# A change to a kernel

A Trainium2 kernel in raw Bass. Each change is traced through the code before it is run; then its result is given, and at the end why.

## The inputs

From the reference program:

~~~python
D_MODEL = 1024
BATCH = 1
SEQ = 256
DEPTH = 2
GRID_W = 64
CTX_LEN = 256
D_FF = ((8 * D_MODEL // 3 + 255) // 256) * 256
HALF_STEP = 0.5
N_MOD = 9
RMS_EPS = 1e-6
NEG_INF = -1e30
CONV_CH = D_MODEL // 4
CONV_K = 3
POOL_CH = D_MODEL // 4
POOL_WINDOWS = (2, 4, 8, 16)
POOL_GROUP = POOL_CH // 4
NA_HEAD_DIM = 64
NA_CH = D_MODEL // 2
NA_HEADS = NA_CH // NA_HEAD_DIM
NA_KH_MAX = 8
NA_KW = 16
NA_QC = 16
NA_KB = NA_QC + NA_KW - 1
D_MIX = CONV_CH + POOL_CH + NA_CH
OFF_B = CONV_CH
OFF_C = 2 * CONV_CH
OFF_P = 3 * CONV_CH
OFF_Q = 3 * CONV_CH + POOL_CH
OFF_K = OFF_Q + NA_CH
OFF_V = OFF_K + NA_CH
D_IN = OFF_V + NA_CH
HEAD_DIM = 64
SWA_Q_HEADS = 8
SWA_KV_HEADS = 2
SWA_WINDOW = 128
SB_HEADS = 8
SB_Q_BLOCK = 128
MOBA_HEADS = 8
MOBA_BLOCK = 256
MOBA_TOPK = 3
MOBA_Q_CHUNK = 16
BRANCH_WIDTH = 512
N_BRANCHES = 3
D_FF_2 = 2816
CONV_WIDTH = 3
ROPE_THETA = 10000.0
D_IN_2 = sum(IN_SIZES)
_drawn_inputs = setup_inputs
def setup_inputs(seed=0):
    out = dict(first_inputs(seed))
    for name, value in second_inputs(seed + 1).items():
        if name != "x":
            out[name + "_2"] = value
    return out
def setup_inputs(seed=0):
    import zlib
    import numpy as np
    out = dict(_drawn_inputs(seed))
    spreads = {}
    factors = {'b_mod': 2.696,
     'norm_g': 3.592,
     'rpb': 8.0,
     'norm_mix_2': 3.762,
     'sinks_2': 7.261,
     'norm_ffn_2': 2.798,
     'conv_b_2': 5.707,
     'norm_final_2': 2.822}
    for name, (base, spread) in spreads.items():
        noise = np.random.default_rng([zlib.crc32(name.encode()), seed]).standard_normal(out[name].shape)
        drawn = base * np.exp(spread * noise) if base else spread * noise
        out[name] = __import__('jax').numpy.asarray(drawn.astype(out[name].dtype))
    for name, factor in factors.items():
        out[name] = (out[name] * factor).astype(out[name].dtype)
    return out
~~~

## The kernel

This version passes the check below. Parts that the changes do not touch are left out, as marked.

~~~python
import concourse.bass as bass
from concourse import mybir
from contextlib import ExitStack
import numpy as np
F32 = mybir.dt.float32
F32R = mybir.dt.float32r
ALU = mybir.AluOpType
ACT = mybir.ActivationFunctionType
AX = mybir.AxisListType
P = 128
D = 1024
KD = D // P
S = 256
DEPTH = 2
DFF = 2816
FT = DFF // P
# ... lines 17 to 19 left out
HD = 64
SCALE = HD ** -0.5
N_IN = 20
N_QKV = 30
N_GATE = 24
SWA_TILES = 6
# ... lines 26 to 29 left out
SLOTS = 4
AHEAD = 3
ROLL = 15 * 31
QUAD = 512
START_QUADS = 4
FINAL_TURNS = {3: (0,), 4: (1, 2), 5: (3,), 6: (4,), 7: (5,)}
FIRST_QUADS = (2, 3, 0, 1)
LAYER_QUADS = 9 * D // QUAD
def constant_table():
# ... lines 39 to 57 stand in the diff
    past = np.where(row[:, None] < row[None, :], 0.0, NEG)
    parts["m_past"] = np.concatenate([past, np.zeros((P, P)), past], 1)
    qcol, kcol = row % 64, np.arange(64)
    start = np.clip(qcol - 8, 0, 48)[:, None]
    ok = (kcol[None, :] >= start) & (kcol[None, :] < start + 16)
    parts["m_near"] = np.where(ok, 3.0e38, NEG)
    t = np.arange(S)
    cnt = np.zeros((P, 2, S))
    for g, w in enumerate((2, 4, 8, 16)):
        lo, hi = np.clip(t - w // 2, 0, S), np.clip(t + w - w // 2, 0, S)
        cnt[HD * (g % 2):HD * (g % 2) + HD, g // 2, :] = 1.0 / (hi - lo).astype(np.float32)
    parts["inv_count"] = cnt.reshape(P, 2 * S)
    at, cols = 0, {}
    for name, a in parts.items():
        cols[name] = (at, at + a.shape[1])
        at += a.shape[1]
    return np.concatenate([a.astype(np.float32) for a in parts.values()], 1), cols
CONSTS, CONST_COLS = constant_table()
FIRST_COLS = CONST_COLS["ident"][1]
# ... lines 77 to 83 left out
def build_program(nc, x, c, ctx, c_ctx, w_mod, b_mod, norm_g, ffn_w_in, ffn_w_out, w_in, conv_w, pool_w,
                  pool_scale, rpb, w_out, final_g, norm_mix_2, w_in_2, b_gate_2, sinks_2, w_branch_2,
                  w_out_2, norm_ffn_2, w_up_2, conv_w_2, conv_b_2, w_down_2, norm_final_2, consts, out):
    K = 1024
    base = 17 * K
    region = {}
    at = base
    for name, size in (("x", 16 * K), ("h", 32 * K), ("g", 40 * K), ("raw", 16 * K), ("hi", 16 * K), ("lo", 16 * K),
                       ("mod", 16 * K), ("bias", 12 * K), ("vt", 9 * K + 256), ("scr", 16 * K)):
        region[name] = at
        at += size
    top = [at]
    def fixed(name, shape, dt, offset):
        return nc.alloc_sbuf_tensor_at(name, shape, dt, offset=offset)
# ... lines 98 to 106 left out
    U = fixed("U", [P, N_IN, 512], F32, region["g"])
# ... lines 108 to 116 left out
    mod_rows = fixed("mod_rows", [P, QUAD], F32, region["mod"] + 4 * K)
    quad_acc = fixed("quad_acc", [P, 2, QUAD], F32, region["mod"] + 4 * K)
    quad_ring = [fixed("quad_ring0", [P, 4, QUAD], F32, region["vt"]), fixed("quad_ring1", [P, 4, QUAD], F32, region["mod"] + 8 * K)]
    quad_first = [fixed("quad_first0", [P, KD, QUAD], F32, region["h"]), fixed("quad_first1", [P, KD, QUAD], F32, region["h"] + 16 * K),
                  fixed("quad_first2", [P, KD, QUAD], F32, region["g"] + 24 * K)]
    X2 = fixed("X2", [P, KD, S], F32, region["x"] + 24 * K)
    gates = fixed("gates", [P, N_GATE, S], F32, region["x"])
    H2_hi = fixed("H2_hi", [P, KD, S], F32R, region["x"] + 32 * K)
    H2_lo = fixed("H2_lo", [P, KD, S], F32R, region["x"] + 40 * K)
    U2 = fixed("U2", [P, N_QKV, S], F32, region["g"])
    merged = fixed("merged", [P, KD, S], F32, region["g"] + 30 * K)
    T2 = fixed("T2", [P, KD, S], F32, region["g"] + 30 * K)
    T_half = [fixed("T_half0", [P, KD, S], F32, region["g"] + 32 * K), fixed("T_half1", [P, KD, S], F32, region["g"] + 8 * K)]
    XG_hi = fixed("XG_hi", [P, KD, S], F32R, region["mod"])
    XG_lo = fixed("XG_lo", [P, KD, S], F32R, region["mod"] + 8 * K)
    spread_copy = fixed("spread_copy", [P, S], F32, region["bias"] + 10 * K)
    G2_hi = fixed("G2_hi", [P, 8, S], F32R, region["g"])
    G2_lo = fixed("G2_lo", [P, 8, S], F32R, region["g"] + 8 * K)
    O_hi = fixed("O_hi", [P, 12, S], F32R, region["mod"])
    O_lo = fixed("O_lo", [P, 12, S], F32R, region["mod"] + 12 * K)
    tokens_out = fixed("tokens_out", [P, 2, D], F32, region["g"] + 16 * K)
# ... lines 138 to 142 left out
    probs_t = fixed("probs_t", [P, 2, 2, 512], F32, region["scr"] + 8 * K)
    sil = fixed("sil", [P, 2, 512], F32, region["scr"])
    g32 = fixed("g32", [P, 2, 512], F32, region["scr"] + 4 * K)
    sq = fixed("sq", [P, 2, 512], F32, region["scr"] + 8 * K)
    sq_sum = fixed("sq_sum", [P, 512], F32, region["scr"] + 12 * K)
    rstd_diag = fixed("rstd_diag", [P, 4, P], F32, region["scr"] + 14 * K)
    sb_z = fixed("sb_z", [P, 4, 2, 384], F32, region["scr"])
# ... lines 150 to 156 stand in the diff
    eps2 = small("eps2", [P, 1])
    gain2 = small("gain2", [P, KD])
    rstd_tok = small("rstd_tok", [P, 4])
    warm = small("warm", [P, 5 + 8 * DEPTH])
    modv = small("modv", [P, 6, 3, KD, 2])
# ... lines 162 to 198 left out
            r += n
    first_pieces = sum(1 for piece in row_pieces if piece[1] == 0)
    def vec(name, index, n=1):
        i = vec_at[name] + index
        return vecs[:, bass.ds(i, n)] if not isinstance(i, int) else vecs[:, i:i + n]
# ... lines 204 to 210 stand in the diff
    STATS = [bank[4], bank[6]]
    MISC, OUT = bank[2], bank[3]
    score2, turn2 = psum[:, 4:6, :], psum[:, 6:8, :]
    BIAS_BANKS = (3, 6, 7)
    def sem(name):
        return nc.alloc_semaphore(name)
    raw_in = [sem(f"raw_in{slot}") for slot in range(SLOTS)]
# ... lines 218 to 228 left out
    acc_free = sem("acc_free")
# ... lines 230 to 273 left out
    misc_read = sem("misc_read")
# ... lines 275 to 290 left out
    sb_scaled = sem("sb_scaled")
    sb_soft = sem("sb_soft")
    sb_diff = sem("sb_diff")
    sb_log = sem("sb_log")
    sb_weight = sem("sb_weight")
# ... lines 296 to 302 stand in the diff
    k_swap_done = sem("k_swap_done")
    merge_step = sem("merge_step")
    final_mul = sem("final_mul")
    final_gain = sem("final_gain")
    final_t = sem("final_t")
# ... lines 308 to 317 left out
        ph = Phase(kind, n, k, width, source, units[0], **more)
        ph.g0 = hidden[0]
        ph.gm0 = hidden[0] - GLU_TILES
        ph.h0 = splits[0] - KD
# ... lines 322 to 327 left out
        before = [p for what, p in plan if what == "gemm"][-1:]
        ph.pend = before[0].quad0 + before[0].n // 4 - 1 if before and before[0].quads else None
# ... lines 330 to 406 left out
        for third, tiles in enumerate(THIRDS):
# ... lines 408 to 414 left out
    for layer in range(DEPTH):
# ... lines 416 to 435 left out
        tiles = (16, 17, 18, 19, 6, 7, 0, 1, 4, 5, 2, 3)
        fill = gemm("fill", 12, KD, width, tile_source(w_in[layer], tiles), moving="h", dst="U", tiles=tiles,
                    widths=(512,) * 4 + (width,) * 8)
        mixed = dict(layer=layer, streams=1 if last else 2, fill=fill)
        plan.append(("mixers", mixed))
        attend = dict(block=1, layer=layer, streams=1 if last else 2, fill=fill, mixed=mixed)
# ... lines 442 to 448 left out
    for layer in range(DEPTH):
        norm("double" if layer == 0 else "plain", gain=("norm_mix", layer * KD))
        gemm("store", SWA_TILES, KD, S, plain_source(w_in_2[layer]), moving="h", dst="U2", f0=0)
        fill = gemm("fill", N_QKV - SWA_TILES + N_GATE, KD, S, plain_source(w_in_2[layer], SWA_TILES * P), moving="h", dst="U2",
                    tiles=tuple(range(SWA_TILES, N_QKV + N_GATE)), widths=(S,) * (N_QKV - SWA_TILES + N_GATE), layer=layer)
        plan.append(("attend", dict(block=2, layer=layer, streams=1, fill=fill)))
# ... lines 455 to 459 left out
             norm_next=n_norm[0])
        norm("plain", gain=("norm_ffn", layer * KD))
        ffn(S, w_up_2[layer], w_down_2[layer], None, True, conv_layer=layer)
    norm("final", gain=("norm_final", 0))
    total = units[0]
    assert quads[0] == DEPTH * LAYER_QUADS
    counts = dict(job=0, masked=0, swa=0, inv=0, pv=0, out=0, vt=0, misc=0, sb=0, rope=0, bias=0)
    all_jobs = []
    def value_step(j, region):
        counts["pv"] += 1
        j["pv"], j["region"], j["out_free"] = counts["pv"], region, counts["out"]
    def out_step(j):
        counts["out"] += 1
        j["out"] = counts["out"]
    def new_job(what, pair, qt, layer):
        swa = what == "swa"
        counts["masked"] += what != "ctx"
        counts["swa"] += swa
        counts["inv"] += 2 if swa else 1
        n = counts["job"]
        counts["job"] += 1
        return dict(n=n, what=what, pair=pair, qt=qt, layer=layer, c0=4 * (n % 4), masked=counts["masked"],
                    swa=counts["swa"], inv=counts["inv"], first=False)
    def add_job(at, j, start, weights, turn, values):
        at(start, "scores", j)
        at(start + weights, "weights", j)
        at(start + turn, "turn", j)
        at(start + values, "values", j)
        if j["what"] != "near" or j["qt"] == 1:
            at(start + values, "out", j)
    IN_TICK = ("values", "sb_values", "weights", "turn", "scores", "sb_scores", "sb_log", "sb_remain", "out", "sb_out",
               "rope_add", "swap", "rope", "turn_v", "bias", "conv_in", "conv_out", "sigmoid", "unit")
    def ordered(ticks):
        return [item for tick in sorted(ticks) for item in sorted(ticks[tick], key=lambda item: IN_TICK.index(item[0]))]
    def block1_items(at_):
        two, layer = at_["streams"] == 2, at_["layer"]
        ticks = {}
        def at(tick, what, arg):
            ticks.setdefault(tick, []).append((what, arg))
        tick = 0
        last_of = {}
        for q in range(at_["fill"].n):
            parts = at_["fill"].more["widths"][q] // S
            for part in range(parts):
                at(tick, "unit", (q, part, parts))
                tick += 1
            last_of[at_["fill"].more["tiles"][q]] = tick - 1
        end = tick
        for j in range(6):
            at(j // 3, "bias", j)
        for j in range(4):
            at(3 + 2 * j, "turn_v", j)
# ... lines 512 to 516 left out
        for m, j in enumerate(jobs):
            if two:
                add_job(at, j, 2 * m, 1, 3, 4)
            else:
                late = m < 7
                add_job(at, j, 2 + 12 * m // 7, 1, 2 + late, 3 + late)
        items = ordered(ticks)
        last_turn = max(i for i, item in enumerate(items) if item[0] == "turn")
        last_value = max(i for i, item in enumerate(items) if item[0] == "values")
        tail = items[last_turn + 1:last_value]
        steps = [("mix_step", k) for k in Y_ORDER]
        items = items[:last_turn] + [("conv_in", None), ("conv_out", None)] + steps[0:1] + [items[last_turn]] + steps[1:2] + \
            [("pooled", None)] + tail + items[last_value:] + steps[2:]
        at_["jobs"] = jobs
        return items
    def block2_items(at_):
        layer = at_["layer"]
        ticks = {}
        def at(tick, what, arg):
# ... lines 536 to 547 stand in the diff
        for m, j in enumerate(jobs):
            add_job(at, j, 3 + 2 * m, 1, 3, 4)
        sb = []
        for pair in range(4):
            z = dict(pair=pair, n=counts["sb"], first=pair == 0)
            counts["sb"] += 1
            sb.append(z)
            at(13 + pair, "sb_scores", z)
            at(17, "sb_log", z)
            at(19 + pair, "sb_remain", z)
            at(21 + pair, "sb_values", z)
            at(21 + pair, "sb_out", z)
        moba = [new_job("moba", pair, 0, layer) for pair in range(4)]
        for m, j in enumerate(moba):
            j["first"] = m == 0
            add_job(at, j, 25 + 4 * m, 2, 3, 4)
        for i, tick in enumerate((42, 44, 48)):
            at(tick, "sigmoid", i)
        at_["jobs"], at_["sb"] = jobs + moba, sb
        return ordered(ticks)
    for kind, ph in plan:
        if kind != "attend":
            continue
        ph["bias0"] = counts["bias"]
        if ph["block"] == 1:
            counts["bias"] += 6
            ph["items"] = block1_items(ph)
        else:
            ph["items"] = block2_items(ph)
        done, seen = [], []
        ph["vt_at"], ph["misc_at"], ph["rope_at"] = {}, {}, {}
        ph["pv0"] = counts["pv"]
        for what, arg in ph["items"]:
# ... lines 581 to 591 left out
                out_step(arg)
            elif what == "scores":
                seen.append(arg["n"])
            elif what == "turn_v":
                ph["vt_at"][arg], ph["misc_at"]["v", arg] = counts["vt"], counts["misc"]
# ... lines 597 to 606 stand in the diff
            all_jobs.append(j)
            j["free_t"] = all_jobs[j["n"] - 2]["pv"] if j["n"] > 1 else 0
        if ph["block"] == 2:
            for z in ph["sb"]:
                z["log0"] = 3 * ph["sb"][0]["n"]
# ... lines 612 to 619 left out
    for kind, ph in plan:
        if kind == "gemm" and ph.kind == "branch":
            ph.more["outs"] = outs
        elif kind == "mixers":
# ... lines 624 to 631 left out
            ph["unit_of"] = {f: ph["fill"].start + q + 1 for q, f in enumerate(ph["fill"].more["tiles"])}
# ... lines 633 to 640 left out
    def stored(at_, tile):
        ph = at_["fill"]
        tiles = ph.more["tiles"]
        return ph.start + (tiles.index(tile) + 1 if tile in tiles else 0)
# ... lines 645 to 647 left out
        what, hp = j["what"], j["pair"]
# ... lines 649 to 691 left out
    def at_least(eng, semaphore, value):
        if isinstance(value, int) and value <= 0:
            return
        eng.wait_ge(semaphore, value)
# ... lines 696 to 699 left out
        if ph.kind in ("glu",) or (m == "h" and ph.more.get("dst") == "U"):
# ... lines 701 to 711 left out
    def _(sp):
# ... lines 713 to 724 left out
        def load(ph, i, u):
            t = ph.start + u + ph.stride * i
            slot = (ph.start + u) % SLOTS
# ... lines 728 to 730 left out
            sp.dma_start(raw[:, slot, 0:kk * cc].rearrange("p (k c) -> p k c", c=cc), weights).then_inc(raw_in[slot], 16)
# ... lines 732 to 738 left out
        for kind, ph in plan:
# ... lines 740 to 767 left out
    def _(act):
        def split_ahead(ph, u, i):
            t = ph.start + u + AHEAD + ph.stride * i
            slot = (ph.start + u + AHEAD) % SLOTS
            if isinstance(t, int) and t >= total:
                return
            act.wait_ge(raw_in[slot], 16 * ((ph.start + u + AHEAD) // SLOTS + 1) + 16 // SLOTS * ph.stride * i)
            at_least(act, acc_done, t - 3)
            act.activation(w_hi[:, slot, :], raw[:, slot, :], ACT.Copy).then_inc(hi_done, 1)
# ... lines 777 to 817 left out
        def high_half(nm, s, k):
            seg = nm["seg"]
            act.wait_ge(n_mul, nm["a0"] + KD * s + k + 1)
            act.activation(H_hi[:, k, s * S:s * S + S], nm["tile"][:, k, :], ACT.Identity,
                           bias=modv[:, seg, 0, k, s:s + 1]).then_inc(h_hi_done, 1)
# ... lines 823 to 846 left out
        def act_gemm(ph):
# ... lines 848 to 865 left out
            def step(i, first, last, n_units=ph.stride):
                for u in range(n_units):
# ... lines 868 to 887 left out
                    elif k == "conv_glu":
# ... lines 889 to 907 left out
                        act.activation(dst[:, u % 2, 0:S], bank[b][:, 0:S], ACT.Identity,
                                       scale=vec("conv_w_2", (layer * 3 + 2) * 2 * FT + f),
                                       bias=vec("conv_b_2", layer * 2 * FT + f)).then_inc(conv0_done, 1)
# ... lines 911 to 940 left out
        def act_norm_stats(nm):
# ... lines 942 to 945 left out
            if nm["kind"] == "first":
                act.wait_ge(tok_sq, 3)
                act.wait_ge(stat_done, 1)
                act.activation(rstd_tok[:, 0:4], row_sum[:, 0:4], ACT.Sqrt, scale=1.0 / D, bias=eps[:, 0:1]).then_inc(rms_done, 1)
# ... lines 950 to 959 left out
        def act_norm(nm):
# ... lines 961 to 976 left out
            if nm["kind"] == "first":
# ... lines 978 to 980 left out
                for k in range(KD):
                    act.wait_ge(n_mul, nm["a0"] + k + 1)
                    for s in range(2):
                        ins = act.activation(H_hi[:, k, s * S:s * S + S], T1[:, k, s * S:s * S + S], ACT.Identity,
                                             bias=modv[:, 0, 0, k, s:s + 1])
# ... lines 986 to 1013 left out
        def act_unit(at_, q, part, parts):
# ... lines 1015 to 1017 left out
            if part == parts - 1:
                f = ph.more["tiles"][q]
# ... lines 1020 to 1024 left out
                elif f < N_QKV:
                    act.activation(U2[:, f, :], src, ACT.Copy).then_inc(acc_free, 1)
                else:
                    act.activation(gates[:, f - N_QKV, :], src, ACT.Identity,
                                   bias=vec("b_gate", at_["layer"] * N_GATE + f - N_QKV)).then_inc(acc_free, 1)
# ... lines 1030 to 1062 left out
        def act_sb_log(z):
            j = z["pair"]
            act.wait_ge(sb_log, z["log0"] + 8 + j)
            act.activation(sb_e[j][:, :, :], sb_e[j][:, :, :], ACT.Ln, bias=ones[:, 0:1]).then_inc(sb_log, 1)
# ... lines 1067 to 1070 left out
        def act_sigmoid(at_, i):
            ph = at_["fill"]
            act.wait_ge(acc_free, ph.start + N_QKV - SWA_TILES + 8 * i + 8)
# ... lines 1074 to 1094 left out
        for kind, ph in plan:
# ... lines 1096 to 1106 left out
    def _(dve):
        def split_ahead(ph, u, i):
            t = ph.start + u + AHEAD + ph.stride * i
            slot = (ph.start + u + AHEAD) % SLOTS
# ... lines 1111 to 1128 left out
        def dve_gains():
            dve.wait_ge(init_copy, n_row_tiles)
            dve.tensor_tensor(gain2[:, :], vec("final_g", 0, KD), vec("norm_mix", 0, KD), ALU.mult).then_inc(gain_done, 1)
# ... lines 1132 to 1135 left out
        def quad_sums(q, to=None):
# ... lines 1137 to 1140 left out
            dve.tensor_reduce(dst, src, AX.X, ALU.add).then_inc(quad_summed, 1)
# ... lines 1142 to 1162 left out
        def quad_fold(q):
# ... lines 1164 to 1168 left out
            dve.tensor_tensor(quad_cols[0:64, 2, :], quad_cols[0:64, 0, :], quad_cols[0:64, 1, :], ALU.add).then_inc(quad_folded, 1)
# ... lines 1170 to 1250 left out
        def spread_raw(ph, u):
# ... lines 1252 to 1254 left out
            dve.tensor_tensor(o, o, spread_copy[:, :], ALU.mult).then_inc(rs_done, 1)
# ... lines 1256 to 1263 left out
        def evict_half(ph, nm, s, u):
# ... lines 1265 to 1270 left out
            dve.scalar_tensor_tensor(X[:, f, cols], o[:, cols], modv[:, ph.more["seg"], 2, f, s:s + 1], X[:, f, cols],
                                     ALU.mult, ALU.add).then_inc(half_free if s == 0 else acc_free, 1)
# ... lines 1273 to 1280 left out
        def scale_half(nm, s, k):
# ... lines 1282 to 1287 left out
            dve.scalar_tensor_tensor(nm["tile"][:, k, :], X[:, k, s * S:s * S + S], modv[:, seg, 1, k, s:s + 1], STATS[s][:, 0:S],
                                     ALU.mult, ALU.mult).then_inc(n_mul, 1)
        def low_half(nm, s, k):
            cols = slice(s * S, s * S + S)
            dve.wait_ge(h_hi_done, nm["h0"] + KD * s + k + 1)
            dve.scalar_tensor_tensor(H_lo[:, k, cols], nm["tile"][:, k, :], modv[:, nm["seg"], 0, k, s:s + 1],
                                     H_hi[:, k, cols].bitcast(F32), ALU.add, ALU.subtract).then_inc(h_lo_done, 1)
# ... lines 1295 to 1324 left out
        def scaled_raw(ph, u):
            t = ph.start + u
            dve.wait_ge(acc_done, t + 1)
            dve.tensor_tensor(U2[:, ph.more["f0"] + u, :], bank[t % 4][:, 0:S], spread_copy[:, :], ALU.mult).then_inc(acc_free, 1)
        def dve_gemm(ph):
# ... lines 1330 to 1339 left out
            def step(i, first, last, n_units=ph.stride):
# ... lines 1341 to 1343 left out
                for u in range(n_units):
# ... lines 1345 to 1356 left out
                    if k == "glu":
                        if v >= 2:
# ... lines 1359 to 1362 left out
                            dve.tensor_tensor(g32[:, v - 2, 0:width], bank[b][:, 0:width], sil[:, v - 2, 0:width],
                                              ALU.mult).then_inc(acc_free, 2)
                    elif k == "conv_glu":
# ... lines 1366 to 1372 left out
                        dve.scalar_tensor_tensor(dst[:, 1:S], bank[b][:, 0:S - 1],
                                                 vec("conv_w_2", (layer * 3 + 1) * 2 * FT + f), dst[:, 1:S],
                                                 ALU.mult, ALU.add).then_inc(conv1_done, 1)
                        dve.wait_ge(conv1_done, m + 1)
                        dve.scalar_tensor_tensor(dst[:, 2:S], bank[b][:, 0:S - 2],
                                                 vec("conv_w_2", layer * 3 * 2 * FT + f), dst[:, 2:S],
                                                 ALU.mult, ALU.add).then_inc(acc_free, 1)
# ... lines 1380 to 1384 left out
                    elif k == "residual":
                        f = 4 * i + u
                        dve.wait_ge(acc_done, t + 1)
                        if ph.more["seg"] is None:
                            dve.tensor_tensor(X2[:, f, :], bank[b][:, 0:S], X2[:, f, :], ALU.add).then_inc(acc_free, 1)
# ... lines 1390 to 1409 left out
                    elif k == "branch":
# ... lines 1411 to 1415 left out
                        if i == 0:
                            dve.tensor_tensor(m, bank[b][:, :], g, ALU.mult).then_inc(acc_free, 1)
                        else:
                            dve.tensor_tensor(tmp, bank[b][:, :], g, ALU.mult).then_inc(acc_free, 1)
                            dve.wait_ge(acc_free, t + 1)
                            dve.tensor_tensor(m, m, tmp, ALU.add).then_inc(merge_step, 1)
# ... lines 1422 to 1437 left out
        def dve_norm_stats(nm):
# ... lines 1439 to 1445 left out
            if nm["kind"] == "double":
                dve.wait_ge(stat_done, nm["set0"] + 1)
                dve.tensor_scalar(rstd_tok[:, 2:4], STAT[:, 0:2], EPS, None, ALU.mult).then_inc(rstd_done, 1)
                dve.wait_ge(rstd_done, nm["root0"] + 1)
                dve.tensor_tensor(rstd_tok[:, 2:4], rstd_tok[:, 2:4], STAT[:, 2:4], ALU.add).then_inc(stat_mixed, 1)
# ... lines 1451 to 1458 left out
        def dve_norm(nm):
# ... lines 1460 to 1474 left out
            if kind == "final":
                dve.wait_ge(rstd_done, nm["root0"] + 1)
                for fh in range(2):
                    dve.wait_ge(final_t, 2)
                    dve.tensor_scalar(tokens_out[:, 0, fh * 512:fh * 512 + 512], bank[4 + fh][:, :], rstd_tok[:, 0:1], None,
                                      ALU.mult).then_inc(final_copy, 1)
                return
            dve.wait_ge(rstd_spread, nm["set0"] + 1)
            if kind == "mod":
                dve.wait_ge(mod_ready, 2 * nm["seg"] + 1)
                seg = nm["seg"]
                for k in range(KD + 2):
                    if k < KD:
                        dve.scalar_tensor_tensor(T1[:, k, 0:S], X[:, k, 0:S], modv[:, seg, 1, k, 0:1], STAT[:, 0:S],
                                                 ALU.mult, ALU.mult).then_inc(n_mul, 1)
                    if k >= 2:
                        dve.wait_ge(h_hi_done, nm["h0"] + k - 1)
                        dve.scalar_tensor_tensor(H_lo[:, k - 2, 0:S], T1[:, k - 2, 0:S], modv[:, seg, 0, k - 2, 0:1],
                                                 H_hi[:, k - 2, 0:S].bitcast(F32), ALU.add, ALU.subtract).then_inc(h_lo_done, 1)
            else:
                dve.tensor_copy(spread_copy[:, :], spread_of(nm)).then_inc(rs_copied, 1)
                for k in range(KD):
# ... lines 1497 to 1505 left out
                    dve.scalar_tensor_tensor(T2[:, k, :], src, gain_of(nm, k), spread_of(nm), ALU.mult, ALU.mult).then_inc(n_mul, 1)
        def dve_renorm():
            for k in range(KD):
                dve.scalar_tensor_tensor(X2[:, k, :], X[:, k, 0:S], vec("final_g", k), STAT[:, 0:S],
                                         ALU.mult, ALU.mult).then_inc(final_mul, 1)
        def dve_conv_in(mx):
# ... lines 1512 to 1514 left out
            dve.tensor_tensor(U[:, 0:2, 0:w], U[:, 4:6, 0:w], U[:, 0:2, 0:w], ALU.mult).then_inc(mix_dve, 1)
            for j in range(2):
# ... lines 1517 to 1519 left out
                dve.scalar_tensor_tensor(y[:, :, 1:S], z[:, :, 0:S - 1], vec("conv_w", layer * 6 + j), y[:, :, 1:S],
                                         ALU.mult, ALU.add).then_inc(mix_dve, 1)
                dve.wait_ge(mix_dve, d0 + 2 * j + 2)
                dve.scalar_tensor_tensor(y[:, :, 0:S - 1], z[:, :, 1:S], vec("conv_w", layer * 6 + 4 + j), y[:, :, 0:S - 1],
                                         ALU.mult, ALU.add).then_inc(mix_dve, 1)
        def dve_conv_out(mx):
# ... lines 1526 to 1529 left out
            dve.tensor_tensor(y, y, U[:, 2:4, 0:w], ALU.mult).then_inc(mix_dve, 1)
# ... lines 1531 to 1541 left out
        def dve_bias(at_, j):
            near = table("m_near").unsqueeze(1).to_broadcast([P, 8, 64])
# ... lines 1544 to 1546 left out
                              ALU.min).then_inc(bias_done, 1)
        def dve_turn_v(at_, j):
            w = P * (4 if at_["block"] == 1 else 2 * len(vt_tiles(at_, j)))
            dve.wait_ge(vt_t, at_["vt_at"][j] + 1)
            dve.tensor_copy(vt[:, vt_col(at_, j):vt_col(at_, j) + w], MISC[:, 0:w]).then_inc(misc_read, 1)
# ... lines 1552 to 1566 stand in the diff
            dve.tensor_copy(k_swap[HD:P, :], U2[0:HD, 4, :]).then_inc(k_swap_done, 1)
            if at_["layer"] == 0:
                dve.wait_ge(s_small, 16 + 64 * DEPTH)
                dve.tensor_scalar(sink[:, :], sink[:, :], -1.0, None, ALU.mult).then_inc(sink_neg, 1)
                dve.wait_ge(sink_neg, 1)
        def dve_scores(at_, j):
            n, c0, what, pair = j["n"], j["c0"], j["what"], j["pair"]
            dve.wait_ge(sc_done, n + 1)
            if what == "near":
# ... lines 1576 to 1578 left out
                dve.tensor_tensor(score2[:, :, 0:S], score2[:, :, 0:S],
                                  bias_t[:, 2 * pair:2 * pair + 2, rr:rr + 4, :].rearrange("p h r k -> p h (r k)"),
                                  ALU.add).then_inc(mask_done, 1)
# ... lines 1582 to 1586 left out
            else:
                mask = table("m_band" if what == "swa" else "m_causal").unsqueeze(1).to_broadcast([P, 2, 384])
                dve.scalar_tensor_tensor(score2[:, :, 0:384], score2[:, :, 0:384], SCALE, mask, ALU.mult, ALU.add) \
# ... lines 1590 to 1654 left out
        def dve_attend(at_):
            for what, arg in at_["items"]:
                if what == "unit":
                    q, part, parts = arg
# ... lines 1659 to 1690 left out
        for kind, ph in plan:
# ... lines 1692 to 1707 left out
    def _(pool):
# ... lines 1709 to 1714 left out
        def pool_w_load(layer):
            for g in range(4):
                lo = HD * (g % 2)
                pool.dma_start(pool_bd[lo:lo + HD, g // 2, lo:lo + HD], pool_w[layer, g]).then_inc(s_small, 16)
# ... lines 1719 to 1725 left out
        def square_sum(r, width):
            nm = norms[r]
            at_least(pool, stat_done, nm["set0"])
            for k in range(1, KD - 1):
# ... lines 1730 to 1732 left out
                pool.tensor_tensor(sq_sum[:, 0:width], sq[:, 0, 0:width] if k == 1 else sq_sum[:, 0:width],
                                   sq[:, k % 2, 0:width], ALU.add).then_inc(sq_added, 1)
        def square_sum_halves(nm):
# ... lines 1736 to 1742 left out
            for s in range(2):
                cols = slice(s * S, s * S + S)
                for k in range(4, KD - 1):
                    pool.wait_ge(sq_done, nm["sq0"] + 4 * s + k + 1)
                    pool.wait_ge(sq_added, nm["add0"] + 3 * s + k - 1)
                    pool.tensor_tensor(sq_sum[:, cols], sq_sum[:, cols], sq[:, k % 2, cols], ALU.add).then_inc(sq_added, 1)
# ... lines 1749 to 1772 left out
        def pool_mixers(mx):
# ... lines 1774 to 1781 left out
            for s in range(streams):
# ... lines 1783 to 1786 left out
                ic = table("inv_count").rearrange("p (j t) -> p j t", t=S)
                src, dst = pool_a, pool_b
                for g, (left, right, lo_, hi_) in enumerate(((1, 0, 1, 280), (1, 1, 2, 279), (2, 2, 4, 277), (4, 4, 8, 272))):
                    step(pool.tensor_tensor(dst[:, :, lo_:hi_], src[:, :, lo_ - left:hi_ - left],
                                           src[:, :, lo_ + right:hi_ + right], ALU.add))
                    rows_ = slice(HD * (g % 2), HD * (g % 2) + HD)
                    step(pool.tensor_tensor(pool_c[rows_, s, g // 2, :], dst[rows_, g // 2, pad:pad + S], ic[rows_, g // 2, :],
                                           ALU.mult))
# ... lines 1795 to 1805 stand in the diff
                pool.wait_ge(mod_ready, 1)
                pool_w_load(0)
                bias_load(0)
            elif kind in ("plain", "double"):
                for k in range(KD):
                    pool.wait_ge(h_hi_done, nm["h0"] + k + 1)
                    pool.tensor_tensor(H2_lo[:, k, :], T2[:, k, :], H2_hi[:, k, :].bitcast(F32), ALU.subtract).then_inc(h_lo_done, 1)
        for kind, ph in plan:
            if kind == "gemm" and ph.kind != "fill":
# ... lines 1815 to 1819 left out
            elif kind == "attend":
                if ph["block"] == 1:
                    if ph["layer"] + 1 < DEPTH:
                        pool.wait_ge(max_done, ph["jobs"][-1]["n"] + 1)
                        pool.wait_ge(mix_pe, 4)
# ... lines 1825 to 1833 stand in the diff
            used = min(P, n_rows - tile * P)
            if tile >= 2:
                pe.wait_ge(init_copy, tile - 1)
            pe.transpose(bank[4 + tile % 2][:, 0:used], rows_in[0:used, tile, :], ident[0:used, 0:used]).then_inc(init_t, 1)
        def pe_tokens():
# ... lines 1839 to 1841 left out
            for q in range(8):
# ... lines 1843 to 1846 left out
                for f in range(4):
                    ins = pe.transpose(bank[q % 4][:, f * P:f * P + P], tokens_in[:, tb, (4 * h + f) * P:(4 * h + f) * P + P], ident)
# ... lines 1849 to 1854 left out
        def pe_quad(q, half, weights):
            at_least(pe, quad_rows, q)
# ... lines 1857 to 2170 left out
        def pe_unit(at_, q, part, parts):
            ph = at_["fill"]
# ... lines 2173 to 2178 left out
            for k in range(KD // parts * part, KD // parts * (part + 1)):
# ... lines 2180 to 2184 left out
            if part == parts - 1:
                ins.then_inc(acc_done, 1)
        def pe_bias(at_, j):
            if j == 0:
                pe.wait_ge(s_tables, 16)
                pe.wait_ge(s_bias, 16 * 16 * (at_["layer"] + 1))
                pe.wait_ge(acc_free, at_["fill"].start)
# ... lines 2192 to 2194 left out
            pe.matmul(bank[BIAS_BANKS[j % 3]][:, :], table("turn"), flat[:, 512 * j:512 * j + 512], start=True, stop=True) \
              .then_inc(bias_pe, 1)
        def pe_turn_v(at_, j):
            src = U if at_["block"] == 1 else U2
            tiles = vt_tiles(at_, j)
            pe.wait_ge(acc_free, stored(at_, tiles[-1]))
            at_least(pe, misc_read, at_["misc_at"]["v", j])
            col = 0
            for tile in tiles:
                for tb in range(4 if at_["block"] == 1 else 2):
# ... lines 2205 to 2215 stand in the diff
            if at_["block"] == 1:
                pe.wait_ge(acc_free, stored(at_, 8 + pair))
            elif what == "swa":
                pe.wait_ge(rope_dve, max(at_["rope_at"][pair], at_["rope_at"][4]))
                pe.wait_ge(k_swap_done, j["layer"] + 1)
            else:
                pe.wait_ge(rope_dve, max(at_["rope_at"][18 + pair], at_["rope_at"][22 + pair]))
# ... lines 2223 to 2228 left out
            for q0, a, b, k0 in segs:
                for e in range(2):
                    rows_ = slice(HD * e, HD * e + HD)
                    if at_["block"] == 1:
                        q, kk = U[rows_, 8 + pair, q0:q0 + P], U[rows_, 12 + pair, k0:k0 + b - a]
                    elif what == "swa":
                        q = U2[rows_, pair, q0:q0 + P]
                        kk = (U2[rows_, 4, 0:b - a] if pair // 2 == e else k_swap[rows_, 0:b - a])
                    else:
                        q, kk = U2[rows_, 18 + pair, q0:q0 + P], U2[rows_, 22 + pair, 0:b - a]
                    ins = pe.matmul(score2[:, e, a:b], q, kk, start=True, stop=True)
            ins.then_inc(sc_done, 1)
        def pe_turn(at_, j):
            n, what = j["n"], j["what"]
            pe.wait_ge(p_ready, n + 1)
            at_least(pe, pt_copy, n)
# ... lines 2245 to 2256 left out
        def pe_values(at_, j):
# ... lines 2258 to 2261 left out
            if what == "near":
                q = j["qt"] * P
                steps = [(pair * 512 + kb * P, kb * P, kb * P + P, q, q + P) for kb in range(4)]
                pe.wait_ge(misc_read, at_["misc_at"]["v", pair] + 1)
            elif what == "ctx":
                steps = [(pair * 512 + (2 + kb) * P, kb * S, kb * S + S, 0, S) for kb in range(2)]
                pe.wait_ge(misc_read, at_["misc_at"]["v", pair] + 1)
            elif what == "swa":
                steps = [(0, 0, S, 0, S), (P, S, 384, P, S)]
                pe.wait_ge(misc_read, at_["misc_at"]["v", 0] + 1)
            else:
                steps = [((5 + pair) * S, 0, S, 0, S), ((5 + pair) * S + P, S, 384, P, S)]
                pe.wait_ge(misc_read, at_["misc_at"]["v", 3 + pair // 2] + 1)
# ... lines 2275 to 2280 left out
        def pe_sb_scores(at_, z):
            j = z["pair"]
            pe.wait_ge(acc_free, max(stored(at_, 6 + j), stored(at_, 10 + j)))
# ... lines 2284 to 2287 left out
            for a, b, k0, q0 in ((0, S, 0, 0), (S, 384, P, P)):
                for e in range(2):
                    rows_ = slice(HD * e, HD * e + HD)
                    ins = pe.matmul(score2[:, e, a:b], U2[rows_, 10 + j, k0:k0 + P], U2[rows_, 6 + j, q0:q0 + b - a],
                                    start=True, stop=True)
            ins.then_inc(sb_scores, 1)
        def pe_sb_remain(at_, z):
# ... lines 2295 to 2299 left out
            for e in range(2):
                x_ = sb_e[z["pair"]][:, e, :]
                pe.matmul(turn2[:, e, 0:S], tri, x_[:, 0:S], start=True, stop=False)
                pe.matmul(turn2[:, e, P:S], ones[:, :], x_[:, S:384], start=False, stop=True)
                ins = pe.matmul(turn2[:, e, S:384], tri, x_[:, S:384], start=True, stop=True)
            ins.then_inc(sb_remain, 1)
        def pe_sb_values(at_, z):
            j = z["pair"]
            pe.wait_ge(sb_weight, z["n"] + 1)
            at_least(pe, o_done, z["out_free"])
            pe.wait_ge(misc_read, at_["misc_at"]["v", 1 + j // 2] + 1)
            o = out_cols(z)
            for i, (v0, a, b, q0, q1) in enumerate((((1 + j) * S, 0, S, 0, S), ((1 + j) * S + P, S, 384, P, S))):
                for e in range(2):
                    ins = pe.matmul(o[HD * e:HD * e + HD, q0:q1], vt[:, v0 + HD * e:v0 + HD * e + HD], sb_z[:, j, e, a:b],
                                    start=i == 0, stop=i == 1)
            ins.then_inc(pv_done, 1)
        def pe_attend(at_):
            if at_["block"] == 2:
                pe.wait_ge(acc_free, at_["fill"].start)
            for what, arg in at_["items"]:
                if what == "unit":
                    pe_unit(at_, *arg)
                elif what == "bias":
# ... lines 2324 to 2331 stand in the diff
                    pe_turn(at_, arg)
                elif what == "values":
                    pe_values(at_, arg)
                elif what == "sb_scores":
                    pe_sb_scores(at_, arg)
# ... lines 2337 to 2344 left out
        for kind, ph in plan:
# ... lines 2346 to 2349 left out
            elif kind == "gemm" and ph.kind != "fill":
# ... lines 2351 to 2374 left out
~~~

## The check

Each version is built for the chip and then run in the instruction-level simulator with its race detector on. The run must end, and the outputs must be finite and agree with the reference within bounds. A version can fail by a data race, a semaphore race, a deadlock, NaN or inf, wrong values, a read of memory that it has not written, or a refusal by the build. The simulator fills memory that was never written with NaN and refuses most reads of bytes that still belong to an earlier tile. The race detector takes semaphore waits and drains, with what follows from them, as order. Queue order serves between TensorE's matmuls and transposes, except in the row-tile case below; on another engine it does not order a compute instruction's write after an earlier compute instruction's read, whatever the distance. It also counts as data races, when nothing orders them, two engines on one PSUM bank and 32-partition quadrant, reads included; two matmuls from different row tiles of one tiling mode into one bank and quadrant; and two Pool instructions in which different Q7 cores both read or both write the same 16 partitions, the cores being counted from each operand's start partition. A wait on an engine's compute instruction covers its earlier compute instructions. Most reads of SBUF or PSUM bytes last written under another tensor's name are refused, padding included.

## Change 1, to the kernel above

~~~diff
--- before.py
+++ after.py
@@ -39,19 +39,12 @@
     parts = {}
     row = np.arange(P)
     parts["ident"] = np.eye(P)
-    rot = np.zeros((P, P))
-    for m in range(P):
-        if m % HD < HD // 2:
-            rot[m + HD // 2, m] = -1.0
-        else:
-            rot[m - HD // 2, m] = 1.0
-    parts["rot"] = rot
     parts["turn"] = (row[:, None] // 64 * 64 + 63 - row[:, None] % 64 == row[None, :]).astype(float)
     parts["tri"] = (row[:, None] >= row[None, :]).astype(float)
     inv = (np.float32(10000.0) ** (-np.arange(0, HD, 2, dtype=np.float32) / np.float32(HD))).astype(np.float32)
     ang = np.arange(S, dtype=np.float32)[None, :] * inv[row % (HD // 2)][:, None]
     parts["cos"] = np.cos(ang.astype(np.float32))
-    parts["sin"] = np.sin(ang.astype(np.float32))
+    parts["sin"] = np.sin(ang.astype(np.float32)) * np.where(row % HD < HD // 2, -1.0, 1.0)[:, None]
     causal = np.where(row[None, :] <= row[:, None], 0.0, NEG)
     parts["m_causal"] = np.concatenate([causal, np.zeros((P, P)), causal], 1)
     parts["m_band"] = np.concatenate([causal, np.where(row[None, :] > row[:, None], 0.0, NEG), causal], 1)
@@ -150,7 +143,7 @@
     sb_e = [fixed(f"sb_e{j}", [P, 2, 384], F32, region["scr"] + 12 * K if j == 3 else region["g"] + (30 + 3 * j) * K)
             for j in range(4)]
     k_swap = fixed("k_swap", [P, S], F32, region["bias"] + 8 * K)
-    rope_t = fixed("rope_t", [P, 2, S], F32, region["bias"] + 9 * K)
+    rope_t = fixed("rope_t", [P, 4, 2, S], F32, region["bias"])
     const = small("const", [P, CONSTS.shape[1]])
     ones = small("ones", [P, P])
     eps = small("eps", [P, 1])
@@ -204,7 +197,7 @@
     def table(name):
         a, b = CONST_COLS[name]
         return const[:, a:b]
-    ident, rot, tri = table("ident"), table("rot"), table("tri")
+    ident, tri = table("ident"), table("tri")
     psum = nc.alloc_psum_tensor("psum", [P, 8, 512], F32)
     bank = [psum[:, b, :] for b in range(8)]
     STAT = bank[4]
@@ -296,7 +289,8 @@
     c_ready = sem("c_ready")
     mix_pool = sem("mix_pool")
     mix_split = sem("mix_split")
-    rope_pe = sem("rope_pe")
+    rope_in = sem("rope_in")
+    rope_sin = sem("rope_sin")
     rope_dve = sem("rope_dve")
     rope_pool = sem("rope_pool")
     gate_done = sem("gate_done")
@@ -536,12 +530,12 @@
             ticks.setdefault(tick, []).append((what, arg))
         for q in range(at_["fill"].n):
             at(q, "unit", (q, 0, 1))
-        for tick, tiles in ((0, (4,)), (1, (0, 1)), (2, (2, 3)), (17, (18, 19)), (20, (22, 23)), (24, (20, 21)), (26, (24, 25))):
+        for tick, tiles in ((0, (0, 1)), (1, (4,)), (2, (2, 3)), (17, (18, 19)), (20, (22, 23)), (24, (20, 21)), (26, (24, 25))):
             r = dict(tiles=tiles, r=counts["rope"])
             counts["rope"] += 1
             at(tick, "rope", r)
             at(tick + 1, "rope_add", r)
-        at(1, "swap", None)
+        at(2, "swap", None)
         for tick, j in ((4, 0), (11, 1), (14, 2), (25, 3), (28, 4)):
             at(tick, "turn_v", j)
         jobs = [new_job("swa", pair, 0, layer) for pair in range(4)]
@@ -597,10 +591,8 @@
                 counts["vt"] += 1
                 counts["misc"] += 1
             elif what == "rope":
-                ph["misc_at"]["r", arg["r"]] = counts["misc"]
                 for tile in arg["tiles"]:
                     ph["rope_at"][tile] = arg["r"] + 1
-                counts["misc"] += 1
         assert done == sorted(done) and seen == sorted(seen)
         ph["outs"] = counts["out"]
         for j in ph["jobs"]:
@@ -1552,15 +1544,14 @@
         def dve_rope(at_, r):
             w = len(r["tiles"])
             sin = table("sin").unsqueeze(1).to_broadcast([P, w, S])
-            dve.wait_ge(rope_pe, r["r"] + 1)
-            at_least(dve, rope_dve, r["r"])
-            dve.tensor_tensor(rope_t[:, 0:w, :], MISC[:, 0:w * S].rearrange("p (f t) -> p f t", t=S), sin, ALU.mult) \
-               .then_inc(misc_read, 1)
+            turned = rope_t[:, r["r"] % 4, 0:w, :]
+            dve.wait_ge(rope_in, 64 * (r["r"] + 1))
+            dve.tensor_tensor(turned, turned, sin, ALU.mult).then_inc(rope_sin, 1)
         def dve_rope_add(at_, r):
             w, t0 = len(r["tiles"]), r["tiles"][0]
             dve.wait_ge(rope_pool, r["r"] + 1)
-            dve.wait_ge(misc_read, at_["misc_at"]["r", r["r"]] + 1)
-            dve.tensor_tensor(U2[:, t0:t0 + w, :], U2[:, t0:t0 + w, :], rope_t[:, 0:w, :], ALU.add).then_inc(rope_dve, 1)
+            dve.wait_ge(rope_sin, r["r"] + 1)
+            dve.tensor_tensor(U2[:, t0:t0 + w, :], U2[:, t0:t0 + w, :], rope_t[:, r["r"] % 4, 0:w, :], ALU.add).then_inc(rope_dve, 1)
         def dve_swap(at_):
             dve.wait_ge(rope_dve, at_["rope_at"][4])
             dve.tensor_copy(k_swap[0:HD, :], U2[HD:P, 4, :])
@@ -1795,11 +1786,26 @@
                     src, dst = dst, src
                 step(pool.tensor_tensor(pool_c[:, s, :, :], pool_c[:, s, :, :], U[:, 6:8, a:a + S], ALU.subtract))
                 assert n[0] == mx["q_pool"][s]
+        def pool_rope_turn(at_, r):
+            w, t0 = len(r["tiles"]), r["tiles"][0]
+            pool.wait_ge(acc_free, at_["fill"].start - SWA_TILES + r["tiles"][-1] + 1)
+            at_least(pool, rope_dve, r["r"] - 3)
+            for a, b in ((0, 32), (32, 0), (64, 96), (96, 64)):
+                pool.dma_start(rope_t[a:a + 32, r["r"] % 4, 0:w, :], U2[b:b + 32, t0:t0 + w, :]).then_inc(rope_in, 16)
         def pool_rope(r):
             w, t0 = len(r["tiles"]), r["tiles"][0]
             cos = table("cos").unsqueeze(1).to_broadcast([P, w, S])
-            pool.wait_ge(rope_pe, r["r"] + 1)
+            pool.wait_ge(rope_in, 64 * (r["r"] + 1))
             pool.tensor_tensor(U2[:, t0:t0 + w, :], U2[:, t0:t0 + w, :], cos, ALU.mult).then_inc(rope_pool, 1)
+        def pool_attend(at_):
+            ropes = [arg for what, arg in at_["items"] if what == "rope"]
+            for r in ropes[0:3]:
+                pool_rope_turn(at_, r)
+            for r in ropes[0:3]:
+                pool_rope(r)
+            for r in ropes[3:]:
+                pool_rope_turn(at_, r)
+                pool_rope(r)
         def pool_norm(nm):
             kind, width = nm["kind"], nm.get("width", S)
             if kind == "first":
@@ -1825,9 +1831,7 @@
                         pool_w_load(ph["layer"] + 1)
                         bias_load(ph["layer"] + 1)
                 else:
-                    for what, arg in ph["items"]:
-                        if what == "rope":
-                            pool_rope(arg)
+                    pool_attend(ph)
     @blk.tensor
     def _(pe):
         def pe_vectors(tile):
@@ -2205,11 +2209,6 @@
                     ins = pe.transpose(MISC[:, col:col + P], src[:, tile, tb * P:tb * P + P], ident)
                     col += P
             ins.then_inc(vt_t, 1)
-        def pe_rope(at_, r):
-            w, t0 = len(r["tiles"]), r["tiles"][0]
-            pe.wait_ge(acc_free, stored(at_, r["tiles"][-1]))
-            at_least(pe, misc_read, at_["misc_at"]["r", r["r"]])
-            pe.matmul(MISC[:, 0:w * S], rot, U2[:, t0:t0 + w, :], start=True, stop=True).then_inc(rope_pe, 1)
         def pe_scores(at_, j):
             n, pair, what = j["n"], j["pair"], j["what"]
             at_least(pe, exp_done, n)
@@ -2324,8 +2323,6 @@
                     pe_bias(at_, arg)
                 elif what == "turn_v":
                     pe_turn_v(at_, arg)
-                elif what == "rope":
-                    pe_rope(at_, arg)
                 elif what == "scores":
                     pe_scores(at_, arg)
                 elif what == "turn":
~~~

### Trace

1. Hunks in order.
- Constants: `rot` (128 columns) is dropped, and `sin` gains a sign per row.
- `rope_t` goes from [P,2,S] at bias+9K to [P,4,2,S] at bias+0.
- The name `rot` leaves the `ident, tri` line.
- Semaphore `rope_pe` becomes `rope_in` and `rope_sin`.
- Rope ticks: (0,1) comes first, then (4,); `swap` moves to tick 2.
- `misc_at["r", ...]` and its `counts["misc"]` step are removed.
- `dve_rope` and `dve_rope_add` use slot `r % 4`, `rope_in` and `rope_sin`.
- Pool gains `pool_rope_turn` (four SBUF-to-SBUF DMAs) and `pool_attend`; `pool_rope` waits on `rope_in`.
- `pe_rope` and its dispatch are removed.

2. Is the rotation the same arithmetic? The old matmul gave out[m] = sum of rot[k,m]·x[k]. That is -x[m+32] for m%64 < 32 and +x[m-32] otherwise. The DMAs write partitions 0:32 from 32:64, 32:64 from 0:32, 64:96 from 96:128, and 96:128 from 64:96. The table multiplies `sin` by -1 exactly where `row % HD < HD // 2`. All four blocks agree in sign and source.

3. Space and aliasing of `rope_t`. It takes 4·2·256·4 = 8192 bytes, bias+0 to bias+8K. `k_swap` starts at bias+8K and is 1 KiB; `spread_copy` is at bias+10K. The new buffer touches neither, while the old one at 9K to 11K did share bytes with `spread_copy`. The region is 12K, so it fits. The offsets of `bias_t` and `flat` are not printed. A block 1 tenant there is finished well before block 2, because the first turn waits on `acc_free` of block 2's store gemm, which follows the whole chain of block 1. Each rope_t slot is fully written, 128 partitions by w tiles, before `turned` is read. The constants shrink by 512 bytes. `FIRST_COLS` is the end of `ident`, which is still first.

4. Legality. Each DMA is [32,w,256] F32 on both sides, with partitions in dim 0, and no cast. Pool may issue it. The DVE multiply has both SBUF inputs starting at partition 0. No PSUM operand reaches Pool.

5. Are the U2 tiles complete before the turn reads them? The wait is `at_["fill"].start - SWA_TILES + r["tiles"][-1] + 1`. For tiles (0,1) it is start-4: store unit 1 evicted. For (4,) it is start-1, and for (2,3) start-2. For (18,19) it is start+14; fill index 13 is tile 19, and `stored` gives start+14 as well. For (24,25) it is start+20, again equal. The source is covered.

6. Removed waits. `misc_read` is now raised only by `dve_turn_v` among the printed block 2 lines, and `counts["misc"]` advances with `turn_v` only, so both sides drop together. No printed line still names `rope_pe` or `rot`.

7. Slot reuse across layers. r runs 0..6 and then 7..13. The turn for r waits `rope_dve >= r - 3`, meaning the add of r-4 is done, the last reader of slot r%4. For r=4 the wait is 1; for r=7 it is 4; for r=13 it is 10. The add itself waits on `rope_sin`, so the DVE multiply is done too. Reuse is ordered.

8. Deadlock? DVE order is tick 0 rope r0; tick 1 add r0, rope r1; tick 2 add r1, swap, rope r2; tick 3 add r2. Pool issues turns 0, 1, 2, then multiplies 0, 1, 2, none needing `rope_dve` above what DVE already gave. For r=3, tiles 18 and 19 are units 12 and 13, and DVE rope comes at tick 17. For r=6, tiles 24 and 25 are units 18 and 19, with tick 26. Swap waits `rope_at[4]` = 2, and add r1 precedes it in tick 2. In layer 1, r=7 needs 4 adds, long done. No cycle appears.

9. What exactly does `rope_in` count? Turns 0, 1 and 2 are issued by
`for r in ropes[0:3]: pool_rope_turn(at_, r)`
with no wait on `rope_in` between them. Each issues four DMAs with `.then_inc(rope_in, 16)`, so up to twelve are in flight on a single semaphore. The readers wait for 64 (r=0), 128 (r=1) and 192 (r=2), on both DVE and Pool.

10. Does something hold turn 1 until turn 0 has landed? Its waits are `acc_free >= start-1` and `rope_dve` at -2, which is skipped. `acc_free` comes from the evictions of the store gemm and says nothing of turn 0's DMAs. Turn 2 waits start-2, already passed. The three groups can therefore overlap.

11. Can the wait for 64 be met otherwise? Suppose three DMAs of turn 0 have given 48, the fourth has given 12 of its 16, and one of turn 1's has given 4. The sum is 64. The Trainium skill's DMA page warns of this case: a DMA's 16 is one step per SDMA engine, engines finish independently, and two in-flight DMAs sharing a semaphore can fill a wait before the earlier one landed. It also says one queue does not order completions. So `rope_in >= 64` may pass with part of `rope_t[:, 0]` unwritten.

12. What follows. DVE's `turned` multiply could read and overwrite slot 0 while a DMA still writes it, and `pool_rope(0)` could overwrite `U2[:, 0:2, :]` while a turn DMA still reads it. These accesses are unordered too, but their root is the ambiguous count. Only 192 counts everything issued so far; 64 and 128 do not.

13. Later groups. r=3 is turned, then `pool_rope(3)` waits 256 before turn 4 is issued, so exactly one group is in flight and that count is whole. In layer 1, r=7, 8 and 9 repeat the fault with waits 512 and 576. The other printed staging keeps `raw_in` per slot, which does not share this trait.

14. Weighing. Arithmetic, slots, capacity and engine order hold. The unsound place is `rope_in` shared by three overlapping groups, first met at `dve.wait_ge(rope_in, 64 * (r["r"] + 1))` with r=0 and its twin in `pool_rope`. The forecast is a semaphore race, with the resulting data race in slot 0 or U2 as the next most likely report. A pass would need the detector to treat DMAs of the Pool queue as completing in order, which the skill page denies.

Verdict before the run: it fails with a semaphore race (chance of passing: 21 in 100).

### Result

The version failed with a semaphore race.

~~~text
SemaphoreRace: DVE (I-10479) waits for semaphore $194 rope_in >= 64, which can be met by Pool (I-13334) (incremented it to 16), Pool (I-13335) (incremented it to 32), Pool (I-13336) (incremented it to 48), Pool (I-13337) (incremented it to 64) and also by Pool (I-13335) (incremented it to 32), Pool (I-13336) (incremented it to 48), Pool (I-13337) (incremented it to 64), Pool (I-13339) (incremented it to 80): on hardware the wait may pass after either.
~~~

## Trying a fix

Step 11 found it: at `rope_in` >= 64, Pool I-13339's 16 can replace I-13334's. The repair needs one semaphore per `rope_t` slot, on both waiting engines. The early `acc_free` bound likely also misses `spread_raw`'s in-place scaling; `stored` restores `pe_rope`'s bound.

~~~diff
--- before.py
+++ after.py
@@ -290,5 +290,5 @@
     mix_pool = sem("mix_pool")
     mix_split = sem("mix_split")
-    rope_in = sem("rope_in")
+    rope_in = [sem(f"rope_in{slot}") for slot in range(4)]
     rope_sin = sem("rope_sin")
     rope_dve = sem("rope_dve")
@@ -1546,5 +1546,5 @@
             sin = table("sin").unsqueeze(1).to_broadcast([P, w, S])
             turned = rope_t[:, r["r"] % 4, 0:w, :]
-            dve.wait_ge(rope_in, 64 * (r["r"] + 1))
+            dve.wait_ge(rope_in[r["r"] % 4], 64 * (r["r"] // 4 + 1))
             dve.tensor_tensor(turned, turned, sin, ALU.mult).then_inc(rope_sin, 1)
         def dve_rope_add(at_, r):
@@ -1789,12 +1789,12 @@
         def pool_rope_turn(at_, r):
             w, t0 = len(r["tiles"]), r["tiles"][0]
-            pool.wait_ge(acc_free, at_["fill"].start - SWA_TILES + r["tiles"][-1] + 1)
+            pool.wait_ge(acc_free, stored(at_, r["tiles"][-1]))
             at_least(pool, rope_dve, r["r"] - 3)
             for a, b in ((0, 32), (32, 0), (64, 96), (96, 64)):
-                pool.dma_start(rope_t[a:a + 32, r["r"] % 4, 0:w, :], U2[b:b + 32, t0:t0 + w, :]).then_inc(rope_in, 16)
+                pool.dma_start(rope_t[a:a + 32, r["r"] % 4, 0:w, :], U2[b:b + 32, t0:t0 + w, :]).then_inc(rope_in[r["r"] % 4], 16)
         def pool_rope(r):
             w, t0 = len(r["tiles"]), r["tiles"][0]
             cos = table("cos").unsqueeze(1).to_broadcast([P, w, S])
-            pool.wait_ge(rope_in, 64 * (r["r"] + 1))
+            pool.wait_ge(rope_in[r["r"] % 4], 64 * (r["r"] // 4 + 1))
             pool.tensor_tensor(U2[:, t0:t0 + w, :], U2[:, t0:t0 + w, :], cos, ALU.mult).then_inc(rope_pool, 1)
         def pool_attend(at_):
~~~

Each wait now counts every increment issued so far on its slot. Turn r + 4 waits for the add of r, which follows both waits of r, so its increments come later. The later `acc_free` bound delays only the first turns and needs nothing from Pool, so no cycle arises. Three more semaphores should fit. The remaining risk is a data race in left-out users of `U2` or of the bias region. Chance of passing: 82 in 100.

The patched version failed with a data race.

~~~text
RaceCondition: Single-core race (core 0)
READ(rope_t_105) without proper synchronization with prior op WRITE(O_lo_86) which is DVE instruction #1981, but this READ is only synchronized with DVE instructions through #1980.
Prior Instruction I-10668 : DVE TensorTensor wait:S[o_step]>=17 out=[dt.float32r@O_lo_86_set+1024:[[3072, 128], [1, 256]]] in=[dt.float32@psum_set+1536:[[4096, 128], [1, 256]], dt.float32@O_hi_85_set+1024:[[3072, 128], [1, 256]]] op=AluOpType.subtract  update:S[o_done]++1
Current Instruction I-10671 : DVE TensorTensor wait:S[rope_sin]>=5 out=[dt.float32@U2_75_set+5632:[[7680, 128], [1, 512]]] in=[dt.float32@U2_75_set+5632:[[7680, 128], [1, 512]], dt.float32@rope_t_105_set:[[2048, 128], [1, 512]]] op=AluOpType.add  update:S[rope_dve]++1
~~~

### A second try, on top of the first

The run shows the `rope_in` fault gone and one it hid: two tensors on the same bytes. `O_lo` starts at mod+12K and holds 12 tiles of 1 KiB, but mod has 16K, so tiles 4 to 11 lie at bias+0 to bias+8K. Element 1024 is tile 4, bias+0, which is slot 0 of `rope_t`. DVE I-10668 stores that tile while I-10671, the add for tiles 22 and 23 (r=4), still needs slot 0. The line at fault moves `rope_t` to bias+0, and step 3 of the trace missed `O_lo`. Another semaphore wait would leave the turned values overwritten. Beyond `O_lo` and `k_swap`, the proven room is the old 2 KiB at bias+9K: one slot, refilled after the previous add.

~~~diff
--- before.py
+++ after.py
@@ -144,5 +144,5 @@
             for j in range(4)]
     k_swap = fixed("k_swap", [P, S], F32, region["bias"] + 8 * K)
-    rope_t = fixed("rope_t", [P, 4, 2, S], F32, region["bias"])
+    rope_t = fixed("rope_t", [P, 2, S], F32, region["bias"] + 9 * K)
     const = small("const", [P, CONSTS.shape[1]])
     ones = small("ones", [P, P])
@@ -1545,5 +1545,5 @@
             w = len(r["tiles"])
             sin = table("sin").unsqueeze(1).to_broadcast([P, w, S])
-            turned = rope_t[:, r["r"] % 4, 0:w, :]
+            turned = rope_t[:, 0:w, :]
             dve.wait_ge(rope_in[r["r"] % 4], 64 * (r["r"] // 4 + 1))
             dve.tensor_tensor(turned, turned, sin, ALU.mult).then_inc(rope_sin, 1)
@@ -1552,5 +1552,5 @@
             dve.wait_ge(rope_pool, r["r"] + 1)
             dve.wait_ge(rope_sin, r["r"] + 1)
-            dve.tensor_tensor(U2[:, t0:t0 + w, :], U2[:, t0:t0 + w, :], rope_t[:, r["r"] % 4, 0:w, :], ALU.add).then_inc(rope_dve, 1)
+            dve.tensor_tensor(U2[:, t0:t0 + w, :], U2[:, t0:t0 + w, :], rope_t[:, 0:w, :], ALU.add).then_inc(rope_dve, 1)
         def dve_swap(at_):
             dve.wait_ge(rope_dve, at_["rope_at"][4])
@@ -1790,7 +1790,7 @@
             w, t0 = len(r["tiles"]), r["tiles"][0]
             pool.wait_ge(acc_free, stored(at_, r["tiles"][-1]))
-            at_least(pool, rope_dve, r["r"] - 3)
+            at_least(pool, rope_dve, r["r"])
             for a, b in ((0, 32), (32, 0), (64, 96), (96, 64)):
-                pool.dma_start(rope_t[a:a + 32, r["r"] % 4, 0:w, :], U2[b:b + 32, t0:t0 + w, :]).then_inc(rope_in[r["r"] % 4], 16)
+                pool.dma_start(rope_t[a:a + 32, 0:w, :], U2[b:b + 32, t0:t0 + w, :]).then_inc(rope_in[r["r"] % 4], 16)
         def pool_rope(r):
             w, t0 = len(r["tiles"]), r["tiles"][0]
@@ -1800,9 +1800,5 @@
         def pool_attend(at_):
             ropes = [arg for what, arg in at_["items"] if what == "rope"]
-            for r in ropes[0:3]:
-                pool_rope_turn(at_, r)
-            for r in ropes[0:3]:
-                pool_rope(r)
-            for r in ropes[3:]:
+            for r in ropes:
                 pool_rope_turn(at_, r)
                 pool_rope(r)
~~~

The buffer returns to bytes that the passing kernel used at this time, clear of `O_lo` and `k_swap`. Turn r waits for `rope_dve` >= r, so the add of r-1 has read the slot. Pool multiplies r-1 before turning r, and DVE adds r-1 before it needs r, so no cycle appears. `spread_copy` shares the bytes; the `acc_free` bound from `stored` covers its readers as before. A hidden race in left-out lines remains possible, but is less likely than a pass. Chance of passing: 86 in 100.

The patched version passed the check.

The pass confirms the joint repair: `rope_in` is unambiguous and `rope_t` ends at bias+11K, clear of `O_lo` (not run on a chip). It gives up the staging of the first three turns. Each turn now also waits for the previous add, which follows both waits on `rope_in`, so this order alone would keep a single count unambiguous, and the four semaphores are kept but no longer needed. No hunk was tested alone. The `spread_raw` reason guessed at left-out lines, yet at bias+9K the later bound also keeps turns off `spread_copy`. "needs nothing from Pool" is false: the store gemm takes Pool's `H2_lo`, issued earlier.

## Why change 1 failed

The check's semaphore rule decides the first fault, backed by the Trainium skill's DMA page: queue order is not completion order. Before, one `rope_pe` increment covered each rotation. The second rule is that a buffer keeps its bytes from first write to last read; `rope_t` had stood above the end of `O_lo`. A chip would be exposed to both: stale data from the shared count, and `O_lo` values added into `U2`. This kernel on a chip: not run.

The trace in hindsight. Steps 9 to 11 decided the first fault. Step 11 used partial counts (48 + 12 + 4); the message uses whole DMAs, and either sum gives 64. Recounted and holding: the `acc_free` bounds start-4, start-1, start-2, start+14 and start+20 as arithmetic; the reuse bounds 1, 4 and 10; the layer 1 waits 512 and 576.

Step 3 compared `rope_t` with `k_swap` and `spread_copy` and left aside the left-out tenants, but the one that mattered was printed: `O_lo`, 12 KiB from mod+12K in a 16 KiB region. So step 14's "slots, capacity" did not hold. Step 12 named slot 0 for a race that followed from the count; the later message about slot 0 had this other root.

Tiles 4 to 11 of `O_lo` are not all written while the ropes run: by the printed ticks the `moba` outputs start at 29, after the last rope add at 27. Which tiles those outputs fill stands in left-out lines, so the single slot of the patched version may not be the only choice of room. The pass settles the signed `sin` and the swapped ticks for the simulator only.

To carry over. When a change issues several DMA groups before waiting on any, check that each intermediate threshold on a shared semaphore can be reached only by the DMAs it is meant to cover. An increment that the wait does not count is harmless when it is ordered after the wait or after the increments that the wait counts. Where groups overlap, one semaphore per in-flight slot is a usual way to get this, with a wait that orders each slot's reuse after its earlier reader. When a buffer moves or grows, compare its byte range with every tensor whose life may overlap its own, those that start in a neighbouring region and run past its end included.
